# A change to a kernel

A Trainium2 kernel in raw Bass for eight cores. Each change is traced through the code before it is run; then its result is given, and at the end why.

## The inputs

From the reference program:

~~~python
D_MODEL = 1024
BATCH = 8
SEQ = 2048
DEPTH = 2
HEAD_DIM = 64
POOL_GROUPS = 4
POOL_WINDOWS = (2, 4, 8, 16)
POOL_GROUP_DIM = 128
POOL_WIDTH = POOL_GROUPS * POOL_GROUP_DIM
DIFF_HEADS = 4
DIFF_QK = DIFF_HEADS * 2 * HEAD_DIM
DIFF_V_DIM = 2 * HEAD_DIM
DIFF_V = DIFF_HEADS * DIFF_V_DIM
FOX_HEADS = 8
FOX_QK = FOX_HEADS * HEAD_DIM
FOX_V = FOX_HEADS * HEAD_DIM
N_BRANCH = 3
BRANCH_WIDTH = 512
ROT_DIM = HEAD_DIM // 4
ROPE_THETA = 500000.0
Q_BLOCK = 128
PLE_DIM = 256
N_GROUPS = 4
EXPERTS_PER_GROUP = 4
N_EXPERTS = N_GROUPS * EXPERTS_PER_GROUP
TOP_K = 2
D_EXPERT = 256
RMS_EPS = 1e-6
IN_SPLITS = (POOL_WIDTH, DIFF_QK, DIFF_QK, DIFF_V, FOX_QK, FOX_QK, FOX_V, FOX_HEADS, N_BRANCH * D_MODEL)
IN_WIDTH = sum(IN_SPLITS)
def setup_inputs(seed: int = 0) -> dict:
    key = jax.random.key(seed)
    ks = jax.random.split(key, 32)
    f32 = jnp.float32
    L, D = DEPTH, D_MODEL
    def nrm(k, shape, scale):
        return jax.random.normal(k, shape, f32) * scale
    def gain(k, shape):
        return 1.0 + 0.05 * jax.random.normal(k, shape, f32)
    return {
        "x": nrm(ks[0], (BATCH, SEQ, D), 1.0),
        "p": nrm(ks[1], (L, BATCH, SEQ, PLE_DIM), 1.0),
        "positions": jnp.broadcast_to(jnp.arange(SEQ, dtype=jnp.int32), (BATCH, SEQ)),
        "attn_norm_g": gain(ks[2], (L, D)),
        "w_in": nrm(ks[3], (L, D, IN_WIDTH), D ** -0.5),
        "pool_w": nrm(ks[4], (L, POOL_GROUPS, POOL_GROUP_DIM, POOL_GROUP_DIM), POOL_GROUP_DIM ** -0.5),
        "pool_scale": gain(ks[5], (L, POOL_WIDTH)),
        "diff_qn_g": gain(ks[6], (L, HEAD_DIM)),
        "diff_kn_g": gain(ks[7], (L, HEAD_DIM)),
        "diff_lambda": nrm(ks[8], (L, 4, HEAD_DIM), 0.1),
        "diff_subln_g": gain(ks[9], (L, DIFF_V_DIM)),
        "fox_qn_g": gain(ks[10], (L, HEAD_DIM)),
        "fox_kn_g": gain(ks[11], (L, HEAD_DIM)),
        "fox_forget_b": 2.0 + 0.1 * jax.random.normal(ks[12], (L, FOX_HEADS), f32),
        "w_branch": nrm(ks[13], (L, N_BRANCH, BRANCH_WIDTH, D), BRANCH_WIDTH ** -0.5),
        "w_out": nrm(ks[14], (L, D, D), D ** -0.5),
        "ffn_norm_g": gain(ks[15], (L, D)),
        "w_route_group": nrm(ks[16], (L, D, N_GROUPS), D ** -0.5),
        "b_route_group": nrm(ks[17], (L, N_GROUPS), 0.01),
        "w_route_expert": nrm(ks[18], (L, D, N_EXPERTS), D ** -0.5),
        "b_route_expert": nrm(ks[19], (L, N_EXPERTS), 0.01),
        "moe_w_gate": nrm(ks[20], (L, N_EXPERTS, D, D_EXPERT), D ** -0.5),
        "moe_w_up": nrm(ks[21], (L, N_EXPERTS, D, D_EXPERT), D ** -0.5),
        "moe_w_down": nrm(ks[22], (L, N_EXPERTS, D_EXPERT, D), D_EXPERT ** -0.5),
        "ple_norm_g": gain(ks[23], (L, D)),
        "w_ple_gate": nrm(ks[24], (L, D, D), D ** -0.5),
        "w_ple": nrm(ks[25], (L, PLE_DIM, D), PLE_DIM ** -0.5),
    }
~~~

## The kernel

This version passes the check below. Parts that the changes do not touch are left out, as marked.

~~~python
import contextlib
import math
import numpy as np
import concourse.bass as bass
import concourse.mybir as mybir
from concourse.bass_utils import run_bass_kernel_spmd
F32 = mybir.dt.float32
BF16 = mybir.dt.bfloat16
I32 = mybir.dt.int32
U32 = mybir.dt.uint32
AF = mybir.ActivationFunctionType
ALU = mybir.AluOpType
AX = mybir.AxisListType
S = 2048
D = 1024
NT = 16
NQ = 4
INW = 6664
EPS = 1e-6
BIG = 30000.0
NJ = 7
HC = 1032
O_POOL, O_DQ, O_DK, O_DV, O_FQ, O_FK, O_FV, O_FZ, O_GZ = 0, 512, 1024, 1536, 2048, 2560, 3072, 3584, 3592
# ... lines 24 to 26 left out
    def up(self, *key):
        return self.add(1, key)
    def dma(self, *key):
        return self.add(16, key)
# ... lines 31 to 34 left out
    def at(self, *key):
        return self.sem, self.table.get((self.name,) + key, 1) if self.table.get("counting") else self.table[(self.name,) + key]
# ... lines 37 to 43 left out
def emit(nc, NL, layer0, table):
    def din(name, shape, dt=F32):
        return nc.dram_tensor(name, list(shape), dt, kind="ExternalInput").ap()
    x_d = din("x", [S, D])
    p_d = din("p", [NL, S, 256])
    pos_d = din("positions", [NT, 128], I32)
# ... lines 50 to 52 left out
    pool_s_d = din("pool_scale", [NL, 512])
# ... lines 54 to 56 left out
    dsub_d = din("diff_subln_g", [NL, 128])
# ... lines 58 to 63 left out
    wrg_d = din("w_route_group", [NL, D, 4])
    brg_d = din("b_route_group", [NL, 4])
    wre_d = din("w_route_expert", [NL, D, 16])
# ... lines 67 to 71 left out
    wp_d = din("w_ple", [NL, 256, D])
    out_d = nc.dram_tensor("out", [S, D], F32, kind="ExternalOutput").ap()
    wgu_s = [nc.dram_tensor("wgu_s%d" % i, [2048, 4096], BF16).ap() for i in range(NL)]
    wdn_s = [nc.dram_tensor("wdn_s%d" % i, [2048, 2048], BF16).ap() for i in range(NL)]
    h_s = nc.dram_tensor("h_s", [NJ * 512, HC // 2], F32).ap()
    x_s = nc.dram_tensor("x_s", [S, D], F32).ap()
    y_s = nc.dram_tensor("y_s", [NJ * 512, D], F32).ap()
    norm_g = (attn_g_d, ffn_g_d, ple_g_d)
    es = contextlib.ExitStack()
    with es:
# ... lines 82 to 84 left out
        def sig(name):
            return Sig(es.enter_context(nc.semaphore(name)), name, table)
        x_sb = sb("x_sb", [128, NT, D], F32)
# ... lines 88 to 107 left out
        hT = sb("hT", [128, 8, S], BF16)
# ... lines 109 to 111 left out
        PR = sb("PR", [128, 8, 512], BF16)
# ... lines 113 to 119 stand in the diff
        sel_last = sb("sel_last", [128, 128], F32)
        mhalf = sb("mhalf", [128, 1], F32)
        ident_b = sb("ident_b", [128, 128], BF16)
        ones_b = sb("ones_b", [128, 128], BF16)
        eps_t = sb("eps_t", [128, 1], F32)
# ... lines 125 to 132 left out
        subg = sb("subg", [128, 128], F32)
        negm = sb("negm", [128, 128], BF16)
        wfz = sb("wfz", [128, 8, 8], BF16)
        poolw = sb("poolw", [128, 4, 128], BF16)
        pools = sb("pools", [128, 4], F32)
        ic16 = sb("ic16", [128, 4, 16], F32)
        lam4 = sb("lam4", [128, 8], F32)
        w_r = sb("w_r", [128, 8, 20], BF16)
# ... lines 141 to 144 left out
        zz = zz2.rearrange("p (t c) -> p t c", c=8)
# ... lines 146 to 154 left out
        OH = TB1f[:, 256:320].rearrange("p (t c) -> p t c", c=4)
# ... lines 156 to 169 left out
        sn = sb("sn", [128, 48], F32)
        PSa = es.enter_context(nc.psum_tensor("PSa", [128, 8, 512], F32))
        pb = [PSa[:, i, :] for i in range(8)]
        def pbb(i):
            return pb[i].bitcast(BF16)
# ... lines 175 to 177 left out
        posi = TB1i[0:NT, 0:128]
# ... lines 179 to 185 left out
        U = [PRf[:, i * 528:(i + 1) * 528] for i in range(3)]
# ... lines 187 to 190 left out
        yTf = yT[:].rearrange("p a s -> p (a s)")
        yTff = yTf.bitcast(F32)
        hrow = yTf[:, 0:NT * HC].rearrange("p (t c) -> p t c", c=HC)
        hrow_f = yTff[:, 0:NT * HC // 2].rearrange("p (t c) -> p t c", c=HC // 2)
        hcomb = hrow_f[:, :, 512:516]
        hTs = [yTf[:, 4096 * i:4096 * (i + 1)].rearrange("p (k s) -> p k s", k=8) for i in range(2)]
        ACT4 = [yTf[:, 8192 + 4096 * i:8192 + 4096 * (i + 1)].rearrange("p (c s) -> p c s", c=8) for i in range(2)]
        hs = yTf[:, 16512:16512 + 4 * HC].rearrange("p (t c) -> p t c", c=HC)
        hs_f = yTff[:, 8256:8256 + 2 * HC].rearrange("p (t c) -> p t c", c=HC // 2)
# ... lines 200 to 205 stand in the diff
        WD = [R16[:, 2048 * i:2048 * (i + 1)].rearrange("p (f d) -> p f d", f=2) for i in range(4)]
        PB = R16[:, 0:4096].rearrange("p (t c) -> p t c", t=NT)
        PT = R16[:, 4096:8192].rearrange("p (k s) -> p k s", k=2)
        WP = PR[:].rearrange("p a c -> p (a c)")[:, 0:2048].rearrange("p (k d) -> p k d", k=2)
        def tsl(t):
            return slice(t * 128, (t + 1) * 128)
        def qsl(q):
# ... lines 213 to 219 stand in the diff
        wsl_load = [sig("wsl_load%d" % i) for i in range(2)]
        wo_load, wr_load, br_load = sig("wo_load"), sig("wr_load"), sig("br_load")
        gu_load, wd_load = [sig("gu_load%d" % i) for i in range(6)], [sig("wd_load%d" % i) for i in range(4)]
# ... lines 223 to 229 stand in the diff
        p_mm, p_raw, p_sq, p_sum, p_rs, p_qn, p_rot, p_qk, k_tp, k_copy = (
            sig(n) for n in ("p_mm", "p_raw", "p_sq", "p_sum", "p_rs", "p_qn", "p_rot", "p_qk", "k_tp", "k_copy"))
        ones_pool, rope_pool, decay_dve, decay_act, vp_pool = (sig(n) for n in ("ones_pool", "rope_pool", "decay_dve", "decay_act", "vp_pool"))
        pwl_load = [sig("pwl_load%d" % i) for i in range(2)]
        s_mm, e_act, av_mm, o_rl, o_a, o_free, o_ss, o_eps, o_rs, y_dve, y_tp, y_copy = (
            sig(n) for n in ("s_mm", "e_act", "av_mm", "o_rl", "o_a", "o_free", "o_ss", "o_eps", "o_rs", "y_dve", "y_tp", "y_copy"))
        x_spill, x_back = [sig("x_spill%d" % i) for i in range(4)], [sig("x_back%d" % i) for i in range(4)]
        gate_mm, br_mm, gate_act, br_dve, out_mm, x_out = (sig(n) for n in ("gate_mm", "br_mm", "gate_act", "br_dve", "out_mm", "x_out"))
        r_mm, r_dve, r_act, rank_mm = (sig(n) for n in ("r_mm", "r_dve", "r_act", "rank_mm"))
        cb_mm, cb_act, eg_mm, eu_mm, eg_act, eu_dve, ea_dve, ed_mm, y_ev, x_moe = (
# ... lines 240 to 245 stand in the diff
        FLAT = [(u, i) for u in UNITS for i in range(36 if u < 4 else 40)]
        flat_no = {k: n for n, k in enumerate(FLAT)}
# ... lines 248 to 320 left out
        slot_no = {k: i for i, k in enumerate(slot_order)}
# ... lines 322 to 326 left out
        def w_view(use, a, n):
            return wsl[slot_no[use] % 2][:, 0:n].rearrange("p (k c) -> p k c", k=a)
        def x_final(e, li, n, t):
            if n == 0 and li == 0:
                e.wait_ge(*x_load[t // 4].at())
            elif n == 0:
                e.wait_ge(*x_ple.at(li - 1, t, 1))
            elif n == 1:
# ... lines 335 to 397 stand in the diff
            return 0.8 - 0.6 * math.exp(-0.3 * (layer0 + li))
        def lambda_dve(e, li):
# ... lines 400 to 403 left out
            e.tensor_reduce(lam4[:, 0:1], lamt[:, 0:64], AX.X, ALU.add).then_inc(*lam_dve.up(li, 2))
# ... lines 405 to 409 left out
            e.wait_ge(*subg_load.at(li))
            e.tensor_scalar(subg[:], subg[:], (1.0 - lam_init(li)) * math.sqrt(128.0), None, ALU.mult).then_inc(*lam_dve.up(li, 6))
# ... lines 412 to 426 stand in the diff
            else:
                e.wait_ge(*G_dve.at(li, "G"))
                e.matmul(pb[5][:, 256:384], sel_last[:], Gc[:].rearrange("p t h -> p (t h)"), start=True, stop=True).then_inc(*Gsel_mm.up(li))
        def forget_act(e, li):
            e.wait_ge(*z_dve.at(li))
            e.activation(zz, zz, AF.Exp, scale=-1.0).then_inc(*z_act.up(li, 0))
            e.wait_ge(*z_act.at(li, 0))
            e.activation(zz, zz, AF.Ln, bias=one_t[:]).then_inc(*z_act.up(li, 1))
        def forget_dve(e, li, part):
# ... lines 436 to 442 stand in the diff
                e.wait_ge(*zsum_mm.at(li))
# ... lines 444 to 510 left out
        def unit_load(e, li, u):
            w_in_v = w_in_d[li].rearrange("(k p) c -> p k c", p=128)
            oq, ok, ov = (O_FQ, O_FK, O_FV) if u >= 4 else (O_DQ, O_DK, O_DV)
            j = u % 4
            use = ("unit", li, u)
            wv = w_view(use, 8, 3072)
            sem = wsl_load[slot_no[use] % 2]
            slot_free(e, *use)
            e.dma_start(out=wv[:, :, 0:128], in_=w_in_v[:, :, oq + j * 128:oq + (j + 1) * 128]).then_inc(*sem.dma(use, 0))
            e.dma_start(out=wv[:, :, 128:256], in_=w_in_v[:, :, ok + j * 128:ok + (j + 1) * 128]).then_inc(*sem.dma(use, 1))
            e.dma_start(out=wv[:, :, 256:384], in_=w_in_v[:, :, ov + j * 128:ov + (j + 1) * 128]).then_inc(*sem.dma(use))
# ... lines 522 to 782 left out
        def y_pe(e, li, u, g):
# ... lines 784 to 786 left out
            for j in range(4):
                ins = e.transpose(bk[:, j * 128:(j + 1) * 128], y_slot(u, g)[:, j, :], ident_b[:])
            ins.then_inc(*y_tp.up(li, u, g))
        def yT_dve(e, li, u, g):
# ... lines 791 to 797 stand in the diff
                proj_pe(e, li, 0, 2 * t + 1)
# ... lines 799 to 839 left out
        def attention_dve(e, li):
# ... lines 841 to 877 left out
                    subnorm_dve(e, li, pu, tile_end(pu, pi))
# ... lines 879 to 885 stand in the diff
            for i in range(2):
# ... lines 887 to 926 left out
        def attention_sp(e, li):
            e.wait_ge(*y_copy.at(li, 7, 3))
            src = xv if li == 0 else x_s.rearrange("(t p) d -> p t d", p=128)
            for i in range(4):
                e.dma_start(out=x_sb[:, 4 * i:4 * i + 4, :], in_=src[:, 4 * i:4 * i + 4, :]).then_inc(*x_back[i].dma(li))
        def spill_sp(e, li):
            for i in range(4):
                e.wait_ge(*x_ple.at(li, 4 * i + 3, 1))
# ... lines 935 to 947 stand in the diff
                    wv = w_view(use, 12, 1536)
                    sem = wsl_load[slot_no[use] % 2]
# ... lines 950 to 955 stand in the diff
            for half in range(2):
                for b in range(12 * half, 12 * half + 12):
                    n = b % 3
                    use = ("branch", li, b)
                    wv = w_view(use, 12, 1536)
                    e.wait_ge(*wsl_load[slot_no[use] % 2].at(use))
                    for q in range(NQ):
                        g = 4 * b + q
                        bg, bb = 2 * (q % 2), 2 * (q % 2) + 1
# ... lines 965 to 975 left out
                for t in range(NT):
                    if t % 4 == 0:
                        e.wait_ge(*br_dve.at(li, br_no(half, 3, 2, t // 4), 1))
                    for cg in range(2):
                        ix = 2 * t + cg
                        if ix >= 4:
                            e.wait_ge(*x_out.at(li, half, (ix - 4) // 2, ix % 2))
# ... lines 983 to 994 stand in the diff
                    dch, n = divmod(b, 3)
                    dc = dch % 4
                    for q in range(NQ):
# ... lines 998 to 1009 left out
                        else:
                            if half and dc == 0 and q == 0:
                                e.wait_ge(*out_mm.at(li, 0, NT - 1, 1))
                            e.tensor_tensor(M4[:, dc, qsl(q)], TF[q], sg[:, 512:1024], ALU.add).then_inc(*br_dve.up(li, g, 1))
                for t in range(NT):
                    for cg in range(2):
                        e.wait_ge(*out_mm.at(li, half, t, cg))
# ... lines 1017 to 1040 stand in the diff
            e.wait_ge(*r_dve.at(li, "de"))
            e.activation(RA, RA, AF.Exp).then_inc(*r_act.up(li, 1))
        def route_dve(e, li):
            def bc4(ap):
# ... lines 1045 to 1051 stand in the diff
            e.tensor_tensor(LE, pl[:, :, 4:20], b_r[:, 4:20].unsqueeze(1).to_broadcast([128, NT, 16]), ALU.add).then_inc(*r_dve.up(li, "le"))
            e.wait_ge(*r_dve.at(li, "le"))
            e.tensor_reduce(gmax, LG, AX.X, ALU.max).then_inc(*r_dve.up(li, "gmax"))
# ... lines 1055 to 1086 left out
            e.tensor_reduce(wsum, RA, AX.X, ALU.add).then_inc(*r_dve.up(li, "wsum"))
# ... lines 1088 to 1090 left out
            e.reciprocal(coef, coef).then_inc(*r_dve.up(li, "coef"))
            e.wait_ge(*r_dve.at(li, "coef"))
# ... lines 1093 to 1100 stand in the diff
                e.wait_ge(*r_dve.at(li, "scan", i))
                e.tensor_tensor(PX[1 - i % 2][:, 8:24, :], PX[i % 2][:, 8:24, :], PX[i % 2][:, 8 - 2 ** i:24 - 2 ** i, :], ALU.add).then_inc(*r_dve.up(li, "scan", i + 1))
            e.wait_ge(*r_dve.at(li, "scan", 4))
            upto = PX[0][:, 8:24, :]
            e.tensor_tensor(rt44, PX[0][:, 23, :].unsqueeze(2).to_broadcast([128, 4, 4]), thr.unsqueeze(1).to_broadcast([128, 4, 4]), ALU.is_gt).then_inc(*r_dve.up(li, "full"))
            e.wait_ge(*r_dve.at(li, "full"))
            e.tensor_reduce(ntile, rt44, AX.X, ALU.add).then_inc(*r_dve.up(li, "ntile"))
            e.tensor_tensor(upto, upto, total, ALU.subtract).then_inc(*r_dve.up(li, "before"))
            e.wait_ge(*r_dve.at(li, "before"))
            e.tensor_tensor(rt44, lower, ntile.unsqueeze(1).to_broadcast([128, 4, 4]), ALU.mult).then_inc(*r_dve.up(li, "below"))
            e.tensor_tensor(upto, upto, rank, ALU.add).then_inc(*r_dve.up(li, "rank"))
# ... lines 1112 to 1227 left out
        def expert_dve(e, li):
            for j in range(NJ):
# ... lines 1230 to 1238 left out
                for tt in range(4):
# ... lines 1240 to 1242 left out
                    for cg in range(2):
                        e.wait_ge(*ed_mm.at(li, j, tt, cg))
                        e.tensor_copy(YS[ix % 3][:, cg * 512:(cg + 1) * 512], pb[4 + (2 * tt + cg) % 3]).then_inc(*y_ev.up(li, j, tt, cg))
        def combine_pool(e, li):
            e.wait_ge(*eu_mm.at(li, 25, 1))
            for cg in range(2):
                use = ("ple", li, cg)
# ... lines 1250 to 1315 stand in the diff
            e.memset(eps_t[:], EPS)
            e.memset(mhalf[:], -0.5)
            e.memset(one_t[:], 1.0).then_inc(*const_pool.up(0))
            e.wait_ge(*const_pool.at(0))
# ... lines 1320 to 1370 left out
        ov = out_d.rearrange("(t p) d -> p t d", p=128)
        block = es.enter_context(nc.Block())
        @block.tensor
        def _(e):
# ... lines 1375 to 1449 stand in the diff
           "w_route_expert", "b_route_expert", "ple_norm_g", "w_ple_gate", "w_ple"]
# ... lines 1451 to 1457 left out
def _run(xin, inputs, layers):
    NL = len(layers)
# ... lines 1460 to 1489 left out
~~~

## The check

Each version is built for the chip and then run in the instruction-level simulator with its race detector on. The run must end, and the outputs must be finite and agree with the reference within bounds. A version can fail by a data race, a semaphore race, a deadlock, NaN or inf, wrong values, a read of memory that it has not written, or a refusal by the build. The simulator fills memory that was never written with NaN and refuses most reads of bytes that still belong to an earlier tile.

## Change 1, to the kernel above

~~~diff
--- before.py
+++ after.py
@@ -113,7 +113,7 @@
         TFa = sb("TFa", [128, 4, 512], F32)
         TF = [TFa[:, i, :] for i in range(4)]
         TB = [sb("TB%d" % i, [128, 1024], BF16) for i in range(2)]
-        g_bc = TFa[:, 0:2, :].rearrange("p a c -> p (a c)")
+        g_bc = [TFa[:, a:a + 2, :].rearrange("p a c -> p (a c)") for a in (2, 0, 2)]
         ident_f = sb("ident_f", [128, 128], F32)
         ones_f = sb("ones_f", [128, 128], F32)
         tri_f = sb("tri_f", [128, 128], F32)
@@ -200,6 +200,7 @@
         hs_comb = hs_f[:, :, 512:516]
         combT = yTff[0:4, 10320:10832]
         YS = [PRf[:, 0:1024], PRf[:, 1024:2048], yTff[:, 10832:11856]]
+        SQN = yTf[:, 16512:17536]
         yg = [yTff[:, 1024 * i:1024 * (i + 1)] for i in range(8)]
         hTf = hT[:].rearrange("p k s -> p (k s)")
         GU = [w[:].rearrange("p (k c) -> p k c", k=8) for w in wsl] + [hTf[:, 4096 * i:4096 * (i + 1)].rearrange("p (k c) -> p k c", k=8) for i in range(4)]
@@ -213,7 +214,7 @@
             return slice(q * 512, (q + 1) * 512)
         const_pool, const_dve, rope_dve, rope_act, pos_pe = sig("const_pool"), sig("const_dve"), sig("rope_dve"), sig("rope_act"), sig("pos_pe")
         x_load = [sig("x_load%d" % i) for i in range(4)]
-        x_store = [sig("x_store%d" % i) for i in range(4)]
+        x_store = [sig("x_store%d" % i) for i in range(6)]
         pos_load, gain_load, qkg_load, ffb_load = sig("pos_load"), sig("gain_load"), [sig("qkg_load%d" % i) for i in range(2)], sig("ffb_load")
         lam_load, subg_load, pools_load = sig("lam_load"), sig("subg_load"), sig("pools_load")
         poolw_load, wfz_load = sig("poolw_load"), sig("wfz_load")
@@ -223,7 +224,7 @@
         conv, zero_store, h_scat, hs_load = sig("conv"), sig("zero_store"), sig("h_scat"), sig("hs_load")
         y_store, yg_load = [sig("y_store%d" % i) for i in range(3)], [sig("yg_load%d" % i) for i in range(8)]
         pe_in_load, wp_load = sig("pe_in_load"), sig("wp_load")
-        sq_done, sum_done, root_done, rinv_done, hn_done, htp_done, hT_done = (sig(n) for n in ("sq_done", "sum_done", "root_done", "rinv_done", "hn_done", "htp_done", "hT_done"))
+        sq_done, eps_done, rinv_done, hn_done, htp_done, hT_done = (sig(n) for n in ("sq_done", "eps_done", "rinv_done", "hn_done", "htp_done", "hT_done"))
         lam_dve, lam_act = sig("lam_dve"), sig("lam_act")
         fz_mm, z_dve, z_act, zsum_mm, G_dve, Gsel_mm = (sig(n) for n in ("fz_mm", "z_dve", "z_act", "zsum_mm", "G_dve", "Gsel_mm"))
         pu_mm, pu_halo, pu_copy, pu_sum, pu_diff, pw_mm, pw_act = (sig(n) for n in ("pu_mm", "pu_halo", "pu_copy", "pu_sum", "pu_diff", "pw_mm", "pw_act"))
@@ -240,6 +241,7 @@
             sig(n) for n in ("cb_mm", "cb_act", "eg_mm", "eu_mm", "eg_act", "eu_dve", "ea_dve", "ed_mm", "y_ev", "x_moe"))
         hs_tp, hs_copy, ct_mm, ct_act = sig("hs_tp"), sig("hs_copy"), sig("ct_mm"), sig("ct_act")
         pt_mm, pt_act, lg_mm, lp_mm, lg_act, lp_dve, x_ple = (sig(n) for n in ("pt_mm", "pt_act", "lg_mm", "lp_mm", "lg_act", "lp_dve", "x_ple"))
+        OUT_TILES = ((0, 4), (4, 8), (8, 12), (12, 14), (14, 15), (15, 16))
         UNITS = range(8)
         DSTEPS = [(T, m) for T in range(8) for m in range(T + 1)]
         FSTEPS = [(q, kb) for q in range(NQ) for kb in range(4 * (q + 1))]
@@ -335,63 +337,88 @@
                 e.wait_ge(*x_out.at(li, 1, t, 1))
             else:
                 e.wait_ge(*x_moe.at(li, t))
-        def norm_sp(e, li, n):
-            if n or li:
-                x_final(e, li, n, NT - 1)
-            e.dma_start(out=g_bc, in_=norm_g[n][li].partition_broadcast(128)).then_inc(*gain_load.dma(li, n))
-        def norm_act(e, li, n):
-            for t in range(NT):
-                x_final(e, li, n, t)
-                if t >= 2:
-                    e.wait_ge(*sum_done.at(li, n, t - 2))
-                elif n == 0 and li == 0:
+        def norm_before(li, n, t):
+            if t:
+                return li, n, t - 1
+            return (li, n - 1, NT - 1) if n else (li - 1, 2, NT - 1)
+        def gain_sp(e, li, n):
+            if n == 0 and li:
+                e.wait_ge(*hn_done.at(li - 1, 2, NT - 1))
+            elif n == 1:
+                e.wait_ge(*br_dve.at(li, 93, 1))
+            elif n == 2:
+                e.wait_ge(*ea_dve.at(li, 4 * NJ - 1, 1))
+            e.dma_start(out=g_bc[n], in_=norm_g[n][li].partition_broadcast(128)).then_inc(*gain_load.dma(li, n))
+        def norm_square(e, li, n, t):
+            x_final(e, li, n, t)
+            if (li, n, t) != (0, 0, 0):
+                e.wait_ge(*sq_done.at(*norm_before(li, n, t)))
+            e.activation(SQN, x_sb[:, t, :], AF.Square, accum_out=sn[:, t:t + 1]).then_inc(*sq_done.up(li, n, t))
+        def norm_root(e, li, n, t):
+            e.wait_ge(*sq_done.at(li, n, t))
+            e.tensor_scalar(sn[:, 16 + t:17 + t], sn[:, t:t + 1], 1.0 / D, EPS, ALU.mult, ALU.add).then_inc(*eps_done.up(li, n, t))
+            e.wait_ge(*eps_done.at(li, n, t))
+            e.tensor_tensor(sn[:, 32 + t:33 + t], sn[:, 16 + t:17 + t], mhalf[:], ALU.pow).then_inc(*rinv_done.up(li, n, t))
+        def norm_scale(e, li, n, t):
+            if t == 0:
+                e.wait_ge(*gain_load.at(li, n))
+                if n == 0 and li == 0:
                     e.wait_ge(*rope_act.at(1))
-                e.activation(TB[t % 2][:], x_sb[:, t, :], AF.Square).then_inc(*sq_done.up(li, n, t))
-            e.wait_ge(*sum_done.at(li, n, NT - 1))
-            e.activation(sn[:, 16:32], sn[:, 0:16], AF.Sqrt, bias=eps_t[:], scale=1.0 / D).then_inc(*root_done.up(li, n))
-            for t in range(NT):
-                e.wait_ge(*htp_done.at(li, n, t))
-                e.copy(hT[:, :, tsl(t)], pbb(t % 2).rearrange("p (k c) -> p k c", k=8)).then_inc(*hT_done.up(li, n, t))
-        def norm_dve(e, li, n):
-            for t in range(NT):
-                e.wait_ge(*sq_done.at(li, n, t))
-                e.tensor_reduce(sn[:, t:t + 1], TB[t % 2][:], AX.X, ALU.add).then_inc(*sum_done.up(li, n, t))
-            e.wait_ge(*root_done.at(li, n))
-            e.reciprocal(sn[:, 32:48], sn[:, 16:32]).then_inc(*rinv_done.up(li, n))
-            e.wait_ge(*rinv_done.at(li, n))
-            e.wait_ge(*gain_load.at(li, n))
-            for t in range(NT):
-                if n == 1:
-                    e.scalar_tensor_tensor(hrow[:, t, 0:D], x_sb[:, t, :], sn[:, 32 + t:33 + t], g_bc, ALU.mult, ALU.mult).then_inc(*hn_done.up(li, n, t))
-                    continue
+            e.wait_ge(*rinv_done.at(li, n, t))
+            if n == 1:
+                out = hrow[:, t, 0:D]
+            else:
+                out = TB[t % 2][:]
                 if t >= 2:
                     e.wait_ge(*htp_done.at(li, n, t - 2))
-                e.scalar_tensor_tensor(TB[t % 2][:], x_sb[:, t, :], sn[:, 32 + t:33 + t], g_bc, ALU.mult, ALU.mult).then_inc(*hn_done.up(li, n, t))
-        def norm_pe(e, li, n):
+            e.scalar_tensor_tensor(out, x_sb[:, t, :], sn[:, 32 + t:33 + t], g_bc[n], ALU.mult, ALU.mult).then_inc(*hn_done.up(li, n, t))
+        def norm_turn(e, li, n, t):
+            e.wait_ge(*hn_done.at(li, n, t))
+            if t >= 2:
+                e.wait_ge(*hT_done.at(li, n, t - 2))
+            elif n == 1:
+                e.wait_ge(*br_dve.at(li, 94, 0))
+            src = hrow[:, t, :] if n == 1 else TB[t % 2]
+            for k in range(8):
+                ins = e.transpose(pbb(t % 2)[:, k * 128:(k + 1) * 128], src[:, k * 128:(k + 1) * 128], ident_b[:])
+            ins.then_inc(*htp_done.up(li, n, t))
+        def norm_copy(e, li, n, t):
+            e.wait_ge(*htp_done.at(li, n, t))
+            e.copy(hT[:, :, tsl(t)], pbb(t % 2).rearrange("p (k c) -> p k c", k=8)).then_inc(*hT_done.up(li, n, t))
+        def first_norm_act(e):
+            for t in range(NT + 2):
+                if t < NT:
+                    norm_square(e, 0, 0, t)
+                if t >= 2:
+                    norm_copy(e, 0, 0, t - 2)
+        def first_norm_pool(e):
             for t in range(NT):
-                e.wait_ge(*hn_done.at(li, n, t))
+                norm_root(e, 0, 0, t)
+                if t == 6:
+                    unit_load(e, 0, 0)
+                    params_pool(e, 0)
+        def first_norm_pe(e):
+            for t in range(NT + 2):
+                if t < NT:
+                    norm_turn(e, 0, 0, t)
                 if t >= 2:
-                    e.wait_ge(*hT_done.at(li, n, t - 2))
-                src = hrow[:, t, :] if n == 1 else TB[t % 2]
-                for k in range(8):
-                    ins = e.transpose(pbb(t % 2)[:, k * 128:(k + 1) * 128], src[:, k * 128:(k + 1) * 128], ident_b[:])
-                ins.then_inc(*htp_done.up(li, n, t))
+                    forget_logit_pe(e, 0, t - 2)
         def params_sp(e, li):
-            e.wait_ge(*rinv_done.at(li, 0))
             for i, (qg, kg) in enumerate(((dqg_d, dkg_d), (fqg_d, fkg_d))):
                 e.dma_start(out=qkg[i][:, 0:64], in_=qg[li].partition_broadcast(128)).then_inc(*qkg_load[i].dma(li, 0))
                 e.dma_start(out=qkg[i][:, 64:128], in_=qg[li].partition_broadcast(128)).then_inc(*qkg_load[i].dma(li, 1))
                 e.dma_start(out=qkg[i][:, 128:192], in_=kg[li].partition_broadcast(128)).then_inc(*qkg_load[i].dma(li, 2))
                 e.dma_start(out=qkg[i][:, 192:256], in_=kg[li].partition_broadcast(128)).then_inc(*qkg_load[i].dma(li, 3))
             e.dma_start(out=ffb_bc[:], in_=ffb_d[li].partition_broadcast(128)).then_inc(*ffb_load.dma(li))
+            e.dma_start(out=subg[:], in_=dsub_d[li].partition_broadcast(128)).then_inc(*subg_load.dma(li))
+            e.dma_start(out=pools[:], in_=pool_s_d[li].rearrange("(g p) -> p g", p=128)).then_inc(*pools_load.dma(li))
+        def lambda_sp(e, li):
             e.wait_ge(*htp_done.at(li, 0, NT - 1))
             e.dma_start(out=lamt, in_=dlam_d[li].partition_broadcast(128)).then_inc(*lam_load.dma(li))
-            e.dma_start(out=subg[:], in_=dsub_d[li].partition_broadcast(128)).then_inc(*subg_load.dma(li))
-            e.dma_start(out=pools[:], in_=pool_s_d[li].rearrange("(g p) -> p g", p=128)).then_inc(*pools_load.dma(li))
         def params_pool(e, li):
             w_in_v = w_in_d[li].rearrange("(k p) c -> p k c", p=128)
             if li:
-                e.wait_ge(*rinv_done.at(li, 0))
+                e.wait_ge(*fz_mm.at(li - 1))
             e.dma_start(out=poolw[:], in_=pool_w_d[li].rearrange("g c d -> c g d")).then_inc(*poolw_load.dma(li))
             e.dma_start(out=wfz[:], in_=w_in_v[:, :, O_FZ:O_FZ + 8]).then_inc(*wfz_load.dma(li))
         def lam_init(li):
@@ -412,15 +439,16 @@
         def lambda_act(e, li):
             e.wait_ge(*lam_dve.at(li, 3))
             e.activation(lam4[:, 2:4], lam4[:, 0:2], AF.Exp).then_inc(*lam_act.up(li))
+        def forget_logit_pe(e, li, t):
+            if t == 0:
+                e.wait_ge(*wfz_load.at(li))
+            e.wait_ge(*hT_done.at(li, 0, t))
+            for k in range(8):
+                ins = e.matmul(pb[2][:, t * 8:(t + 1) * 8], hT[:, k, tsl(t)], wfz[:, k, :], start=(k == 0), stop=(k == 7))
+            if t == NT - 1:
+                ins.then_inc(*fz_mm.up(li))
         def forget_pe(e, li, part):
-            if part == 0:
-                e.wait_ge(*wfz_load.at(li))
-                for t in range(NT):
-                    e.wait_ge(*hT_done.at(li, 0, t))
-                    for k in range(8):
-                        ins = e.matmul(pb[4][:, t * 8:(t + 1) * 8], hT[:, k, tsl(t)], wfz[:, k, :], start=(k == 0), stop=(k == 7))
-                ins.then_inc(*fz_mm.up(li))
-            elif part == 1:
+            if part == 1:
                 e.wait_ge(*z_act.at(li, 1))
                 e.matmul(pb[5][:, 0:128], tri_f[:], zz2, start=True, stop=True)
                 e.matmul(pb[5][:, 128:256], ones_f[:], zz2, start=True, stop=True).then_inc(*zsum_mm.up(li))
@@ -436,7 +464,7 @@
             if part == 0:
                 e.wait_ge(*fz_mm.at(li))
                 e.wait_ge(*ffb_load.at(li))
-                e.tensor_tensor(zz, pb[4][:, 0:128].rearrange("p (t h) -> p t h", h=8),
+                e.tensor_tensor(zz, pb[2][:, 0:128].rearrange("p (t h) -> p t h", h=8),
                                 ffb_bc[:].unsqueeze(1).to_broadcast([128, NT, 8]), ALU.add).then_inc(*z_dve.up(li))
                 e.memset(carry[:, 0, :], 0.0).then_inc(*G_dve.up(li, "zero"))
             elif part == 1:
@@ -791,7 +819,6 @@
             e.wait_ge(*y_tp.at(li, u, g))
             e.tensor_copy(yT[:, 4 + u, qsl(g)], pbb(job_bank("Y", u, g))[:, 0:512]).then_inc(*y_copy.up(li, u, g))
         def attention_pe(e, li):
-            forget_pe(e, li, 0)
             e.wait_ge(*ones_pool.at(li))
             for t in range(NT):
                 proj_pe(e, li, 0, 2 * t)
@@ -879,7 +906,6 @@
             out_dve(e, li, 7, 3)
             yT_dve(e, li, 7, 3)
         def attention_pool(e, li):
-            unit_load(e, li, 0)
             unit_load(e, li, 1)
             e.wait_ge(*htp_done.at(li, 0, NT - 1))
             x_region_free(e, li)
@@ -935,13 +961,15 @@
                 e.dma_start(out=x_s.rearrange("(t p) d -> p t d", p=128)[:, 4 * i:4 * i + 4, :], in_=x_sb[:, 4 * i:4 * i + 4, :]).then_inc(*x_spill[i].dma(li))
         def branch_pool(e, li):
             w_in_v = w_in_d[li].rearrange("(k p) c -> p k c", p=128)
+            e.dma_start(out=w_r[:, :, 0:4], in_=wrg_d[li].rearrange("(k p) c -> p k c", p=128)).then_inc(*wr_load.dma(li, 0))
+            e.dma_start(out=w_r[:, :, 4:20], in_=wre_d[li].rearrange("(k p) c -> p k c", p=128)).then_inc(*wr_load.dma(li))
             for half in range(2):
                 for b in range(12 * half, 12 * half + 12):
                     if b == 2:
                         e.wait_ge(*pw_mm.at(li, 7, 3))
-                    if b == 12:
+                    if b == 14:
                         e.wait_ge(*out_mm.at(li, 0, NT - 1, 1))
-                    if b in (2, 12):
+                    if b in (2, 14):
                         e.dma_start(out=WO, in_=w_out_d[li].rearrange("(k p) d -> p k d", p=128)[:, 4 * half:4 * half + 4, :]).then_inc(*wo_load.dma(li, half))
                     dch, n = divmod(b, 3)
                     use = ("branch", li, b)
@@ -950,6 +978,8 @@
                     slot_free(e, *use)
                     e.dma_start(out=wv[:, 0:8, :], in_=w_in_v[:, :, O_GZ + n * D + dch * 128:O_GZ + n * D + (dch + 1) * 128]).then_inc(*sem.dma(use, 0))
                     e.dma_start(out=wv[:, 8:12, :], in_=w_br_d[li, n].rearrange("(k p) d -> p k d", p=128)[:, :, dch * 128:(dch + 1) * 128]).then_inc(*sem.dma(use))
+            for t in range(NT):
+                norm_root(e, li, 1, t)
         def branch_pe(e, li):
             e.wait_ge(*y_copy.at(li, 7, 3))
             e.wait_ge(*pw_act.at(li, 7, 3))
@@ -983,12 +1013,25 @@
                         for dc in range(4):
                             ins = e.matmul(pb[4 + ix % 4], M4[:, dc, tsl(t)], WO[:, dc, cg * 512:(cg + 1) * 512], start=(dc == 0), stop=(dc == 3))
                         ins.then_inc(*out_mm.up(li, half, t, cg))
+                    if half and t >= 2:
+                        norm_turn(e, li, 1, t - 2)
+                    if half and t >= 4:
+                        route_logit_pe(e, li, t - 4)
+            for t in range(NT, NT + 4):
+                if t < NT + 2:
+                    norm_turn(e, li, 1, t - 2)
+                route_logit_pe(e, li, t - 4)
         def branch_act(e, li):
             for g in range(96):
                 e.wait_ge(*gate_mm.at(li, g))
                 if g >= 2:
                     e.wait_ge(*br_dve.at(li, g - 2, 1 if ((g - 2) // 4) % 3 else 0))
                 e.activation(TB[g % 2][:, 0:512], pb[2 * (g % 2)], AF.Sigmoid).then_inc(*gate_act.up(li, g))
+            for t in range(NT + 2):
+                if t < NT:
+                    norm_square(e, li, 1, t)
+                if t >= 2:
+                    norm_copy(e, li, 1, t - 2)
         def branch_dve(e, li):
             for half in range(2):
                 for b in range(12 * half, 12 * half + 12):
@@ -1017,24 +1060,27 @@
                         if half == 0 and t % 4 == 0 and cg == 0:
                             e.wait_ge(*x_back[t // 4].at(li))
                         e.tensor_tensor(x_sb[:, t, cg * 512:(cg + 1) * 512], x_sb[:, t, cg * 512:(cg + 1) * 512], pb[4 + (2 * t + cg) % 4], ALU.add).then_inc(*x_out.up(li, half, t, cg))
-        def route_pool(e, li):
-            e.dma_start(out=w_r[:, :, 0:4], in_=wrg_d[li].rearrange("(k p) c -> p k c", p=128)).then_inc(*wr_load.dma(li, 0))
-            e.dma_start(out=w_r[:, :, 4:20], in_=wre_d[li].rearrange("(k p) c -> p k c", p=128)).then_inc(*wr_load.dma(li))
+                    if half and t:
+                        norm_scale(e, li, 1, t - 1)
+            norm_scale(e, li, 1, NT - 1)
         def route_sp(e, li):
             if li:
-                e.wait_ge(*rinv_done.at(li, 1))
+                e.wait_ge(*r_dve.at(li - 1, "le"))
             e.dma_start(out=b_r[:, 0:4], in_=brg_d[li].partition_broadcast(128)).then_inc(*br_load.dma(li, 0))
             e.dma_start(out=b_r[:, 4:20], in_=bre_d[li].partition_broadcast(128)).then_inc(*br_load.dma(li))
+        def route_logit_pe(e, li, t):
+            if t == 0:
+                e.wait_ge(*wr_load.at(li))
+                e.wait_ge(*br_dve.at(li, 95, 0))
+            e.wait_ge(*hT_done.at(li, 1, t))
+            for k in range(8):
+                ins = e.matmul(pb[2][:, t * 20:(t + 1) * 20], hT[:, k, tsl(t)], w_r[:, k, :], start=(k == 0), stop=(k == 7))
+            if t == NT - 1:
+                ins.then_inc(*r_mm.up(li))
         def route_pe(e, li):
-            e.wait_ge(*wr_load.at(li))
-            e.wait_ge(*hT_done.at(li, 1, NT - 1))
-            for t in range(NT):
-                for k in range(8):
-                    ins = e.matmul(pb[0][:, t * 20:(t + 1) * 20], hT[:, k, tsl(t)], w_r[:, k, :], start=(k == 0), stop=(k == 7))
-            ins.then_inc(*r_mm.up(li))
             e.wait_ge(*r_dve.at(li, "onehot"))
-            e.matmul(pb[1][:, 0:64], tri_f[:], OH.rearrange("p t c -> p (t c)"), start=True, stop=True)
-            e.matmul(pb[1][:, 64:128], ones_f[:], OH.rearrange("p t c -> p (t c)"), start=True, stop=True).then_inc(*rank_mm.up(li))
+            e.matmul(pb[3][:, 0:64], tri_f[:], OH.rearrange("p t c -> p (t c)"), start=True, stop=True)
+            e.matmul(pb[3][:, 64:128], ones_f[:], OH.rearrange("p t c -> p (t c)"), start=True, stop=True).then_inc(*rank_mm.up(li))
         def route_act(e, li):
             e.wait_ge(*r_dve.at(li, "dg"))
             e.activation(RA[:, :, 0:4], RA[:, :, 0:4], AF.Exp).then_inc(*r_act.up(li, 0))
@@ -1045,7 +1091,7 @@
                 return ap.unsqueeze(2).to_broadcast([128, NT, 4])
             def bc16(ap):
                 return ap.unsqueeze(2).to_broadcast([128, NT, 16])
-            pl = pb[0][:, 0:320].rearrange("p (t c) -> p t c", c=20)
+            pl = pb[2][:, 0:320].rearrange("p (t c) -> p t c", c=20)
             e.wait_ge(*r_mm.at(li))
             e.wait_ge(*br_load.at(li))
             e.tensor_tensor(LG, pl[:, :, 0:4], b_r[:, 0:4].unsqueeze(1).to_broadcast([128, NT, 4]), ALU.add).then_inc(*r_dve.up(li, "lg"))
@@ -1093,8 +1139,8 @@
             e.tensor_tensor(comb, RA, bc16(coef), ALU.mult).then_inc(*r_dve.up(li, "comb"))
             e.wait_ge(*r_dve.at(li, "comb"))
             e.tensor_reduce(hcomb, comb.rearrange("p t (g x) -> p t x g", g=4), AX.X, ALU.add).then_inc(*r_dve.up(li, "hcomb"))
-            rank = pb[1][:, 0:64].rearrange("p (t c) -> p t c", c=4)
-            total = pb[1][:, 64:128].rearrange("p (t c) -> p t c", c=4)
+            rank = pb[3][:, 0:64].rearrange("p (t c) -> p t c", c=4)
+            total = pb[3][:, 64:128].rearrange("p (t c) -> p t c", c=4)
             e.wait_ge(*rank_mm.at(li))
             e.tensor_copy(PX[0][:, 8:24, :], total).then_inc(*r_dve.up(li, "scan", 0))
             for i in range(4):
@@ -1250,66 +1296,116 @@
                 e.dma_start(out=w_view(use, 8, 4096), in_=wpg_d[li].rearrange("(k p) c -> p k c", p=128)[:, :, cg * 512:(cg + 1) * 512]).then_inc(*wsl_load[slot_no[use] % 2].dma(use))
             for i in range(3):
                 e.wait_ge(*y_store[(4 * NJ - 1 - i) % 3].at(li, 4 * NJ - 1 - i))
+            e.dma_start(out=PB, in_=p_d[li].rearrange("(t p) c -> p t c", p=128)).then_inc(*pe_in_load.dma(li))
+            e.dma_start(out=WP, in_=wp_d[li].rearrange("(k p) d -> p k d", p=128)).then_inc(*wp_load.dma(li))
             for t in range(NT):
                 if t >= 8:
+                    norm_root(e, li, 2, t - 8)
                     e.wait_ge(*x_moe.at(li, t - 8))
                 e.indirect_dma_start(out=yg[t % 8], out_offset=None, in_=y_s, in_offset=bass.IndirectOffsetOnAxis(ap=pos_u[:, t:t + 1], axis=0)).then_inc(*yg_load[t % 8].dma(li, t))
-        def combine_dve(e, li):
+        def combine_dve(e, li, t):
+            e.wait_ge(*yg_load[t % 8].at(li, t))
+            e.tensor_tensor(x_sb[:, t, :], x_sb[:, t, :], yg[t % 8], ALU.add).then_inc(*x_moe.up(li, t))
+        def embed_turn_pe(e, li, t):
+            if t == 0:
+                e.wait_ge(*pe_in_load.at(li))
+            if t >= 2:
+                e.wait_ge(*pt_act.at(li, t - 2))
+            for k in range(2):
+                ins = e.transpose(pbb(2 + t % 2)[:, k * 128:(k + 1) * 128], PB[:, t, k * 128:(k + 1) * 128], ident_b[:])
+            ins.then_inc(*pt_mm.up(li, t))
+        def embed_pe(e, li, cg, t):
+            use = ("ple", li, cg)
+            wv = w_view(use, 8, 4096)
+            ba, bb = 4 + 2 * (t % 2), 5 + 2 * (t % 2)
+            pc, pt = (cg, t - 2) if t >= 2 else (cg - 1, t + 14)
+            if t == 0:
+                e.wait_ge(*wsl_load[slot_no[use] % 2].at(use))
+            if cg == 0:
+                e.wait_ge(*hT_done.at(li, 2, t))
+            if pc >= 0:
+                e.wait_ge(*lg_act.at(li, pc, pt))
+            for k in range(8):
+                ins = e.matmul(pb[ba], hT[:, k, tsl(t)], wv[:, k, :], start=(k == 0), stop=(k == 7))
+            ins.then_inc(*lg_mm.up(li, cg, t))
+            if cg == 0 and t == 0:
+                e.wait_ge(*wp_load.at(li))
+                e.wait_ge(*pt_act.at(li, NT - 1))
+            if pc >= 0:
+                e.wait_ge(*lp_dve.at(li, pc, pt))
+            for k in range(2):
+                ins = e.matmul(pb[bb], PT[:, k, tsl(t)], WP[:, k, cg * 512:(cg + 1) * 512], start=(k == 0), stop=(k == 1))
+            ins.then_inc(*lp_mm.up(li, cg, t))
+        def embed_gate_act(e, li, cg, t):
+            pc, pt = (cg, t - 2) if t >= 2 else (cg - 1, t + 14)
+            e.wait_ge(*lg_mm.at(li, cg, t))
+            if pc >= 0:
+                e.wait_ge(*x_ple.at(li, pt, pc))
+            e.activation(TF[t % 2], pb[4 + 2 * (t % 2)], AF.Sigmoid).then_inc(*lg_act.up(li, cg, t))
+        def embed_dve(e, li, cg, t):
+            tf = TF[t % 2]
+            e.wait_ge(*lg_act.at(li, cg, t))
+            e.wait_ge(*lp_mm.at(li, cg, t))
+            e.tensor_tensor(tf, tf, pb[5 + 2 * (t % 2)], ALU.mult).then_inc(*lp_dve.up(li, cg, t))
+            e.wait_ge(*lp_dve.at(li, cg, t))
+            e.tensor_tensor(x_sb[:, t, cg * 512:(cg + 1) * 512], x_sb[:, t, cg * 512:(cg + 1) * 512], tf, ALU.add).then_inc(*x_ple.up(li, t, cg))
+        def last_part_pe(e, li):
             for t in range(NT):
-                e.wait_ge(*yg_load[t % 8].at(li, t))
-                e.tensor_tensor(x_sb[:, t, :], x_sb[:, t, :], yg[t % 8], ALU.add).then_inc(*x_moe.up(li, t))
-        def ple_pool(e, li):
-            e.wait_ge(*ed_mm.at(li, NJ - 1, 3, 1))
-            e.dma_start(out=PB, in_=p_d[li].rearrange("(t p) c -> p t c", p=128)).then_inc(*pe_in_load.dma(li))
-            e.dma_start(out=WP, in_=wp_d[li].rearrange("(k p) d -> p k d", p=128)).then_inc(*wp_load.dma(li))
-        def ple_pe(e, li):
-            e.wait_ge(*pe_in_load.at(li))
-            for t in range(NT):
-                if t >= 2:
-                    e.wait_ge(*pt_act.at(li, t - 2))
-                for k in range(2):
-                    ins = e.transpose(pbb(2 + t % 2)[:, k * 128:(k + 1) * 128], PB[:, t, k * 128:(k + 1) * 128], ident_b[:])
-                ins.then_inc(*pt_mm.up(li, t))
-            e.wait_ge(*wp_load.at(li))
-            e.wait_ge(*hT_done.at(li, 2, NT - 1))
-            e.wait_ge(*pt_act.at(li, NT - 1))
-            for cg in range(2):
-                use = ("ple", li, cg)
-                wv = w_view(use, 8, 4096)
-                e.wait_ge(*wsl_load[slot_no[use] % 2].at(use))
-                for t in range(NT):
-                    ba, bb = 4 + 2 * (t % 2), 5 + 2 * (t % 2)
-                    pc, pt = (cg, t - 2) if t >= 2 else (cg - 1, t + 14)
-                    if pc >= 0:
-                        e.wait_ge(*lg_act.at(li, pc, pt))
-                    for k in range(8):
-                        ins = e.matmul(pb[ba], hT[:, k, tsl(t)], wv[:, k, :], start=(k == 0), stop=(k == 7))
-                    ins.then_inc(*lg_mm.up(li, cg, t))
-                    if pc >= 0:
-                        e.wait_ge(*lp_dve.at(li, pc, pt))
-                    for k in range(2):
-                        ins = e.matmul(pb[bb], PT[:, k, tsl(t)], WP[:, k, cg * 512:(cg + 1) * 512], start=(k == 0), stop=(k == 1))
-                    ins.then_inc(*lp_mm.up(li, cg, t))
-        def ple_act(e, li):
+                embed_turn_pe(e, li, t)
+            for s_ in range(NT + 2):
+                if s_ >= 2:
+                    embed_pe(e, li, 0, s_ - 2)
+                if 1 <= s_ <= NT:
+                    norm_turn(e, li, 2, s_ - 1)
+            nxt = li + 1 < NL
+            for s_ in range(NT + 4 if nxt else NT):
+                if s_ < NT:
+                    embed_pe(e, li, 1, s_)
+                if nxt and 2 <= s_ < NT + 2:
+                    norm_turn(e, li + 1, 0, s_ - 2)
+                if nxt and s_ >= 4:
+                    forget_logit_pe(e, li + 1, s_ - 4)
+        def last_part_act(e, li):
             for t in range(NT):
                 e.wait_ge(*pt_mm.at(li, t))
                 e.copy(PT[:, :, tsl(t)], pbb(2 + t % 2)[:, 0:256].rearrange("p (k c) -> p k c", k=2)).then_inc(*pt_act.up(li, t))
-            for cg in range(2):
+            for s_ in range(NT + 2):
+                if s_ < NT:
+                    norm_square(e, li, 2, s_)
+                if 1 <= s_ <= NT:
+                    norm_copy(e, li, 2, s_ - 1)
+                if s_ >= 2:
+                    embed_gate_act(e, li, 0, s_ - 2)
+            nxt = li + 1 < NL
+            for s_ in range(NT + 2 if nxt else NT):
+                if s_ < NT:
+                    embed_gate_act(e, li, 1, s_)
+                if nxt and 1 <= s_ <= NT:
+                    norm_square(e, li + 1, 0, s_ - 1)
+                if nxt and s_ >= 2:
+                    norm_copy(e, li + 1, 0, s_ - 2)
+        def last_part_dve(e, li):
+            for s_ in range(NT + 3):
+                if s_ < NT:
+                    combine_dve(e, li, s_)
+                if 1 <= s_ <= NT:
+                    norm_scale(e, li, 2, s_ - 1)
+                if s_ >= 3:
+                    embed_dve(e, li, 0, s_ - 3)
+            nxt = li + 1 < NL
+            for s_ in range(NT + 1 if nxt else NT):
+                if s_ < NT:
+                    embed_dve(e, li, 1, s_)
+                if nxt and s_:
+                    norm_scale(e, li + 1, 0, s_ - 1)
+        def last_part_pool(e, li):
+            for t in range(8, NT):
+                norm_root(e, li, 2, t)
+            if li + 1 < NL:
+                unit_load(e, li + 1, 0)
+                params_pool(e, li + 1)
                 for t in range(NT):
-                    pc, pt = (cg, t - 2) if t >= 2 else (cg - 1, t + 14)
-                    e.wait_ge(*lg_mm.at(li, cg, t))
-                    if pc >= 0:
-                        e.wait_ge(*x_ple.at(li, pt, pc))
-                    e.activation(TF[t % 2], pb[4 + 2 * (t % 2)], AF.Sigmoid).then_inc(*lg_act.up(li, cg, t))
-        def ple_dve(e, li):
-            for cg in range(2):
-                for t in range(NT):
-                    tf = TF[t % 2]
-                    e.wait_ge(*lg_act.at(li, cg, t))
-                    e.wait_ge(*lp_mm.at(li, cg, t))
-                    e.tensor_tensor(tf, tf, pb[5 + 2 * (t % 2)], ALU.mult).then_inc(*lp_dve.up(li, cg, t))
-                    e.wait_ge(*lp_dve.at(li, cg, t))
-                    e.tensor_tensor(x_sb[:, t, cg * 512:(cg + 1) * 512], x_sb[:, t, cg * 512:(cg + 1) * 512], tf, ALU.add).then_inc(*x_ple.up(li, t, cg))
+                    norm_root(e, li + 1, 0, t)
         def const_of_pool(e):
             e.memset(ones_f[:], 1.0)
             e.memset(ones_b[:], 1.0)
@@ -1375,75 +1471,73 @@
             e.wait_ge(*const_pool.at(2))
             e.wait_ge(*rope_dve.at("posf"))
             e.transpose(pb[0][:, 0:NT], posf, ident_f[0:NT, 0:NT]).then_inc(*pos_pe.up())
+            first_norm_pe(e)
             for li in range(NL):
-                norm_pe(e, li, 0)
                 attention_pe(e, li)
                 branch_pe(e, li)
-                norm_pe(e, li, 1)
                 route_pe(e, li)
                 expert_pe(e, li)
-                norm_pe(e, li, 2)
-                ple_pe(e, li)
+                last_part_pe(e, li)
         @block.scalar
         def _(e):
             rope_of_act(e)
+            first_norm_act(e)
             for li in range(NL):
-                norm_act(e, li, 0)
                 lambda_act(e, li)
                 attention_act(e, li)
                 branch_act(e, li)
-                norm_act(e, li, 1)
                 route_act(e, li)
                 expert_act(e, li)
-                norm_act(e, li, 2)
-                ple_act(e, li)
+                last_part_act(e, li)
         @block.vector
         def _(e):
             const_of_dve(e)
+            for t in range(NT):
+                norm_scale(e, 0, 0, t)
             for li in range(NL):
-                norm_dve(e, li, 0)
                 lambda_dve(e, li)
                 attention_dve(e, li)
                 branch_dve(e, li)
-                norm_dve(e, li, 1)
                 route_dve(e, li)
                 expert_dve(e, li)
-                combine_dve(e, li)
-                norm_dve(e, li, 2)
-                ple_dve(e, li)
+                last_part_dve(e, li)
         @block.gpsimd
         def _(e):
             const_of_pool(e)
+            first_norm_pool(e)
             for li in range(NL):
-                params_pool(e, li)
                 attention_pool(e, li)
                 branch_pool(e, li)
-                route_pool(e, li)
                 expert_pool(e, li)
                 combine_pool(e, li)
-                ple_pool(e, li)
+                last_part_pool(e, li)
             e.wait_ge(*wsl_load[slot_no[("ple", NL - 1, 1)] % 2].at(("ple", NL - 1, 1)))
         @block.sync
         def _(e):
             for i in range(4):
                 e.dma_start(out=x_sb[:, 4 * i:4 * i + 4, :], in_=xv[:, 4 * i:4 * i + 4, :]).then_inc(*x_load[i].dma())
-            e.dma_start(out=posi, in_=pos_d).then_inc(*pos_load.dma())
-            e.wait_ge(*const_pool.at(2))
-            e.dma_start(out=h_s.rearrange("(j p) c -> p j c", p=128), in_=hrow_f[:, 0:1, :].to_broadcast([128, 4 * NJ, HC // 2])).then_inc(*zero_store.dma())
+                if i == 0:
+                    gain_sp(e, 0, 0)
+                    e.dma_start(out=posi, in_=pos_d).then_inc(*pos_load.dma())
+            params_sp(e, 0)
             for li in range(NL):
-                norm_sp(e, li, 0)
-                params_sp(e, li)
+                lambda_sp(e, li)
+                if li == 0:
+                    e.wait_ge(*const_pool.at(2))
+                    e.dma_start(out=h_s.rearrange("(j p) c -> p j c", p=128), in_=hrow_f[:, 0:1, :].to_broadcast([128, 4 * NJ, HC // 2])).then_inc(*zero_store.dma())
                 attention_sp(e, li)
-                norm_sp(e, li, 1)
                 route_sp(e, li)
+                gain_sp(e, li, 1)
                 expert_sp(e, li)
-                norm_sp(e, li, 2)
+                gain_sp(e, li, 2)
                 if li + 1 < NL:
+                    gain_sp(e, li + 1, 0)
+                    params_sp(e, li + 1)
                     spill_sp(e, li)
-            for i in range(4):
-                e.wait_ge(*x_ple.at(NL - 1, 4 * i + 3, 1))
-                e.dma_start(out=ov[:, 4 * i:4 * i + 4, :], in_=x_sb[:, 4 * i:4 * i + 4, :]).then_inc(*x_store[i].dma())
-            for i in range(4):
+            for i, (a, b) in enumerate(OUT_TILES):
+                e.wait_ge(*x_ple.at(NL - 1, b - 1, 1))
+                e.dma_start(out=ov[:, a:b, :], in_=x_sb[:, a:b, :]).then_inc(*x_store[i].dma())
+            for i in range(len(OUT_TILES)):
                 e.wait_ge(*x_store[i].at())
 W_NAMES = ["attn_norm_g", "w_in", "pool_w", "pool_scale", "diff_qn_g", "diff_kn_g", "diff_lambda", "diff_subln_g",
            "fox_qn_g", "fox_kn_g", "fox_forget_b", "w_branch", "w_out", "ffn_norm_g", "w_route_group", "b_route_group",
~~~

### Trace

**Step 1. The diff in order.**
- `g_bc` becomes three views: TF[2:4], TF[0:2], TF[2:4].
- `SQN` is new at yTf 16512:17536. `x_store` grows to six semaphores, with `OUT_TILES`.
- `sum_done` and `root_done` go, and `eps_done` comes.
- The norms are split per tile: square on ACT, root on Pool, scale on DVE, transposes on PE into pb[0]/pb[1], copy on ACT into hT. `first_norm_*` runs layer 0's first norm.
- `params_sp`, `lambda_sp` and `params_pool` change their waits and places. The forget logits move from pb[4] to pb[2].
- `unit_load(e, li, 0)` leaves `attention_pool`. The `w_r` loads move to the head of `branch_pool`, and WO's second half loads at b == 14.
- The second norm and the route logits (pb[2], ranks in pb[3]) enter the branch functions.
- Combine, the third norm, the embedding and the next layer's first norm are interleaved in `last_part_*`. The block bodies are reordered, and the zero store comes later.

**Step 2. Gain buffers.** `gain_sp` for n = 1 writes TF[0:2] after `br_dve.at(li, 93, 1)`. Group 93 is b = 23, q = 1, whose last operation reads TF[1]; group 92 on the same DVE queue is earlier. For n = 2 the embedding uses TF[0] and TF[1] while the gain sits in TF[2:4], so they are disjoint. The next layer's n = 0 gain waits `hn_done.at(li - 1, 2, NT - 1)`, the last reader. Whether the start-up rope code touches TF[2:4] is in left-out lines.

**Step 3. SQN.** For n = 1, `hrow` ends at 16 * 1032 = 16512, exactly where SQN begins. For n = 2, SQN lies inside `hs`, but the square waits `x_moe`, after the experts are done; `yg` ends at yTf 16384. Successive squares wait `sq_done` of `norm_before`, so the rewrite of SQN is ordered. `sn` is float32, so the accumulator output lands in a full-precision column.

**Step 4. Root on Pool.** `norm_root` reads SBUF only, so the rule that GpSimd cannot touch PSUM is respected. `mhalf` is set before `const_pool.up(0)`, and Pool waits for `const_pool.at(0)`. The add of EPS is followed by a wait on `eps_done` before the pow. Whether Pool accepts pow the Trainium skill does not say.

**Step 5. First norm, run by hand.** Is there a cycle between the new per-tile queues and the weight load that was moved into the Pool loop?

ACT, from `first_norm_act`, issues in this order:
- t = 0: square 0
- t = 1: square 1
- t = 2: square 2, copy 0
- t = 3: square 3, copy 1
- t = 4: square 4, copy 2
- t = 5: square 5, copy 3
- t = 6: square 6, copy 4

Copy 3 begins with `e.wait_ge(*htp_done.at(li, n, t))` for tile 3, so square 6 stands behind transpose 3.

PE, from `first_norm_pe`:
- t = 0: turn 0
- t = 1: turn 1
- t = 2: turn 2, which needs `hT_done` 0, then `forget_logit_pe(e, 0, 0)`
- t = 3: turn 3, then logit 1

Logit 0 begins with `if t == 0: e.wait_ge(*wfz_load.at(li))`. So turn 3 stands behind the arrival of `wfz`.

Pool, from `first_norm_pool`, runs `norm_root(e, 0, 0, t)` for t = 0 to 6, and only after root 6 reaches `if t == 6:` with `unit_load(e, 0, 0)` and `params_pool(e, 0)`. The DMA that increments `wfz_load` is the last line of `params_pool`. Root 6 begins with `e.wait_ge(*sq_done.at(li, n, t))` for t = 6.

**Step 6. Closing the chain.** Turn 3 waits, by PE order, for `wfz_load`. `wfz_load` waits, by Pool order, for root 6. Root 6 waits for `sq_done` 6. Square 6 waits, by ACT order, for copy 3. Copy 3 waits for `htp_done` 3, which turn 3 raises. That is a ring of three engines.

Could another load feed `wfz_load` for layer 0? The old call `params_pool(e, li)` is removed from the gpsimd loop, and the only printed calls are at t == 6 and, for li + 1, in `last_part_pool`. `const_of_pool` runs before, with some lines left out; the old code loaded `wfz` only through `params_pool`, and the diff does not add a load to that function.

Could the counts let a wait through early? `sq_done` is raised once per square; after square 5 it stands at 6, and root 6 needs 7. `htp_done` stands at 3 after turn 2, and copy 3 needs 4. `wfz_load` stands at 0, and PE needs 16. None is met.

Could an engine pass over its blocked wait? The Trainium skill's TensorE page has only LDWEIGHTS pulled ahead of in-flight matmuls, with MATMULs in program order; its GPSIMD and ACT queues are strict FIFO. These waits are also separate sequencer instructions in each stream. Nothing passes.

DVE does not help: scale 4 and 5 wait `htp_done` of tiles 2 and 3, so it also stops at tile 5. The ring closes on every schedule.

**Step 7. The remaining places, briefly.**
- In `last_part_pool`, `unit_load(e, li + 1, 0)` comes after roots 8 to 15 of n = 2 and shares its slot parity with the first ple use, if the slot order runs ple 0, ple 1, unit 0; that list is left out. The PE stream reaches `lg_mm` of ple 0 without the next layer's roots, so there is no cycle on that order.
- `params_pool(li + 1)` overwrites `poolw`, and Pool waited `pw_mm.at(li, 7, 3)` at b == 2.
- Copies of the next layer's hT tile t follow `x_ple(li, t, 1)`, hence embedding matmul t of cg 1, the last reader of that tile.
- In the branch, turn 0 waits `br_dve` 94 (banks 0 and 1) and logit 0 waits `br_dve` 95 (banks 2 and 3).
- At b == 14 Pool waits `out_mm` of half 0, which needs only b up to 11, so that wait is met.
- Whether the projection writes pb[2] before DVE reads the forget logits depends on left-out banks; so does whoever waits for the later zero store. Both come after the first norm.

**Step 8. Weighing.** The ring in step 6 sits in the first norm of layer 0, is built of printed lines only, and does not depend on timing. The unseen matters of steps 2 and 7 are possible at most. The forecast is that PE stops at `wfz_load`, ACT at copy 3 and Pool at root 6, and the run never ends.

Verdict before the run: it deadlocks (chance of passing: 3 in 100).

### Result

The version deadlocked.

~~~text
DeadlockException: Deadlock detected!
simulate(): machine quiescent with 5 timeline(s) still parked — deadlock:
  Core 0: PE waits for PL, PL waits for ACT, ACT waits for PE.
  Core 0: PE is stuck at I-77 (EventSemaphore, just before kernel.py:447): wfz_load (Sem124) is 0 and must be >= 16. PL I-32076 (DMACopy, kernel.py:423) would add 16, but comes 8 instructions after I-32068, where PL is stuck; 1 more instruction would add to it.
  Core 0: PL is stuck at I-32068 (EventSemaphore, just before kernel.py:359): sq_done (Sem157) is 6 and must be >= 7. ACT I-21468 (Activation, kernel.py:356) would add 1, but comes 4 instructions after I-21464, where ACT is stuck; 89 more instructions would add to it.
  Core 0: ACT is stuck at I-21464 (EventSemaphore, just before kernel.py:387): htp_done (Sem161) is 3 and must be >= 4. PE I-96 (Matmult, kernel.py:383) would add 1, but comes 19 instructions after I-77, where PE is stuck; 92 more instructions would add to it.
  Core 0: SP is stuck at I-34027 (EventSemaphore, just before kernel.py:417): htp_done (Sem161) is 3 and must be >= 16. PE I-96 (Matmult, kernel.py:383) would add 1, but comes 19 instructions after I-77, where PE is stuck; 92 more instructions would add to it.
  Core 0: DVE is stuck at I-25745 (EventSemaphore, just before kernel.py:374): htp_done (Sem161) is 3 and must be >= 4. PE I-96 (Matmult, kernel.py:383) would add 1, but comes 19 instructions after I-77, where PE is stuck; 92 more instructions would add to it.
~~~

## Trying a fix

Steps 5 and 6 found this ring. PE I-77 sees `wfz_load` at 0 of 16, PL I-32068 sees `sq_done` at 6 of 7, and ACT I-21464 sees `htp_done` at 3 of 4. The change's `if t == 6:` closes it; any t up to 5 would open it.

~~~diff
--- before.py
+++ after.py
@@ -395,5 +395,5 @@
             for t in range(NT):
                 norm_root(e, 0, 0, t)
-                if t == 6:
+                if t == 2:
                     unit_load(e, 0, 0)
                     params_pool(e, 0)
~~~

Root 2 needs only square 2, which ACT issues before copy 0, so `wfz` is requested without turn 3. Logit 0 can then pass and turn 3 follows. The printed last-part queues show no similar ring, because `params_pool` comes before the next layer's roots. No space or count changes. The left-out uses of TF[2:4], pb[2] and the zero store's readers could hide a race, and the first norm now runs past them for the first time. Chance of passing: 72 in 100.

The patched version passed the check.

The run confirms that asking for `wfz` after root 2 opens the ring, and that no fault hidden behind it shows in this check; the patched version was not run on a chip. The patch cures the fault. It keeps the change's split norms and gives up only the later place of the three unit loads and of `params_pool`. Logit 0 placed behind turn 3 on PE would also have opened the ring.

## Why change 1 failed

The deciding rule comes from the code: each stream meets its waits in program order. A load may stand partway through Pool's loop only if no root before it needs PE work that stands behind the wait for that load.

Before the change no such path existed: Pool had no norm root and called `params_pool` ahead of `attention_pool`, while the logits came in `attention_pe`, after all of `norm_pe`.

The Trainium skill's TensorE page lets only LDWEIGHTS overtake in-flight MATMULs and keeps ACT and Pool queues FIFO, so a chip would hang too (not run).

The trace in hindsight. The forecast was right, and steps 5 and 6 decided it; their counts agree with the message, and so does DVE stopped at tile 5. The unseen matters of steps 2 and 7 were named as possible at most, while step 3 found SQN ordered; the patched version passed the simulator with those lines unchanged, which settles them for that check only. Pool's pow was left open in step 4; the message shows Pool past roots 0 to 5, so the build accepted it. Step 2 on the rope code and step 7 on the slot order, projection banks and zero store rested on left-out lines.

To carry over. When a phase is split per tile across engines and a load is placed partway through one engine's loop, check that no iteration before the load needs, through the other engines' program order, work that stands behind the wait for that load.
